# A change to a kernel

A Trainium2 kernel in Tile. Each change is traced through the code before it is run; then its result is given, and at the end why.

## The inputs

From the reference program:

~~~python
D_MODEL = 1024
BATCH = 1
SEQ = 2048
DEPTH = 1
DEC_BATCH = 8
DEC_SEQ = 16
PAST_LEN = 512
CHUNK = 64
HEAD_DIM = 64
N_FOX = 6
N_RWKV = 6
N_MEM = 4
W_FOX = N_FOX * HEAD_DIM
W_RWKV = N_RWKV * HEAD_DIM
W_MEM = N_MEM * HEAD_DIM
D_MIX = W_FOX + W_RWKV + W_MEM
N_MEM_TOK = 256
LORA_W = 32
LORA_A = 32
Q_BLOCK = 128
NORM_EPS = 1e-6
GN_EPS = 64e-5
FOX_COLS = 4 * W_FOX + N_FOX
RWKV_COLS = 4 * W_RWKV + LORA_W + LORA_A
MEM_COLS = 2 * W_MEM
N_IN = FOX_COLS + RWKV_COLS + MEM_COLS
kernel_name = "fox_rwkv7_memxattn_streaming_step"
_drawn_inputs = setup_inputs
def setup_inputs(seed: int = 0) -> dict:
    key = jax.random.key(seed)
    ks = iter(jax.random.split(key, 48))
    def nrm(shape, s=1.0):
        return s * jax.random.normal(next(ks), shape, jnp.float32)
    def gain(shape):
        return 1.0 + 0.05 * nrm(shape)
    return {
        "x_prompt": nrm((BATCH, SEQ, D_MODEL)),
        "x_sample": nrm((DEC_BATCH, DEC_SEQ, D_MODEL)),
        "mem_prompt": nrm((BATCH, N_MEM_TOK, D_MODEL)),
        "cache_fox_k": nrm((DEPTH, DEC_BATCH, PAST_LEN, N_FOX, HEAD_DIM)),
        "cache_fox_v": nrm((DEPTH, DEC_BATCH, PAST_LEN, N_FOX, HEAD_DIM)),
        "cache_fox_logf": jax.nn.log_sigmoid(2.0 + nrm((DEPTH, DEC_BATCH, PAST_LEN, N_FOX))),
        "cache_mem_k": nrm((DEPTH, DEC_BATCH, N_MEM_TOK, N_MEM, HEAD_DIM)),
        "cache_mem_v": nrm((DEPTH, DEC_BATCH, N_MEM_TOK, N_MEM, HEAD_DIM)),
        "state_rwkv": nrm((DEPTH, DEC_BATCH, N_RWKV, HEAD_DIM, HEAD_DIM), 0.3),
        "state_rwkv_shift": nrm((DEPTH, DEC_BATCH, 1, RWKV_COLS)),
        "norm_g": gain((DEPTH, D_MODEL)),
        "w_in": nrm((DEPTH, D_MODEL, N_IN), D_MODEL ** -0.5),
        "fox_q_g": gain((DEPTH, HEAD_DIM)),
        "fox_k_g": gain((DEPTH, HEAD_DIM)),
        "fox_b_f": 2.0 + 0.1 * nrm((DEPTH, N_FOX)),
        "rwkv_mu": jax.random.uniform(next(ks), (DEPTH, RWKV_COLS), jnp.float32, 0.1, 0.9),
        "rwkv_w0": -0.5 + 0.5 * nrm((DEPTH, W_RWKV)),
        "rwkv_w_up": nrm((DEPTH, LORA_W, W_RWKV), 0.3 * LORA_W ** -0.5),
        "rwkv_a0": 0.1 * nrm((DEPTH, W_RWKV)),
        "rwkv_a_up": nrm((DEPTH, LORA_A, W_RWKV), 0.5 * LORA_A ** -0.5),
        "rwkv_k_k": 0.85 + 0.05 * nrm((DEPTH, W_RWKV)),
        "rwkv_k_a": gain((DEPTH, W_RWKV)),
        "rwkv_r_k": 0.1 * nrm((DEPTH, W_RWKV)),
        "rwkv_gn_w": gain((DEPTH, W_RWKV)),
        "rwkv_gn_b": 0.01 * nrm((DEPTH, W_RWKV)),
        "mem_norm_g": gain((DEPTH, D_MODEL)),
        "w_mem_kv": nrm((DEPTH, D_MODEL, 2 * W_MEM), D_MODEL ** -0.5),
        "mem_q_g": gain((DEPTH, HEAD_DIM)),
        "mem_k_g": gain((DEPTH, HEAD_DIM)),
        "w_out": nrm((DEPTH, D_MIX, D_MODEL), D_MIX ** -0.5),
    }
def setup_inputs(seed=0):
    import zlib
    import numpy as np
    out = dict(_drawn_inputs(seed))
    spreads = {}
    factors = {'cache_fox_logf': 3.513,
     'fox_q_g': 21.475,
     'rwkv_k_k': 89.248,
     'rwkv_gn_w': 4.286,
     'rwkv_gn_b': 34.599,
     'mem_q_g': 21.369}
    for name, (base, spread) in spreads.items():
        noise = np.random.default_rng([zlib.crc32(name.encode()), seed]).standard_normal(out[name].shape)
        drawn = base * np.exp(spread * noise) if base else spread * noise
        out[name] = __import__('jax').numpy.asarray(drawn.astype(out[name].dtype))
    for name, factor in factors.items():
        out[name] = (out[name] * factor).astype(out[name].dtype)
    return out
~~~

## The kernel

This version passes the check below. Parts that the changes do not touch are left out, as marked.

~~~python
import collections
import math
from contextlib import ExitStack
import concourse.bass as bass
import concourse.tile as tile
from concourse import mybir
from concourse._compat import with_exitstack
F32 = mybir.dt.float32
F32R = mybir.dt.float32r
BF16 = mybir.dt.bfloat16
AF = mybir.ActivationFunctionType
ALU = mybir.AluOpType
AX = mybir.AxisListType
D = 1024
KC = 8
XKB = 8
# ... lines 17 to 23 stand in the diff
WRAW, WHL = 2, 4
PART = 0.8
XW = -1
XH = 0.98
X0, X3, X1, X2 = 0.02, 0.35, 0.6, 0.8
CUT = ((0, 3, 5, 8), (0, 3, 5, 8), (0, 3, 5, 8), (0, 2, 4, 8))
TP = 2048
NT = 2176
NTT = 17
FQ, FK, FV, FG = 0, 384, 768, 1158
RW = 1542
LORA = RW + 1152
RG = RW + 1216
MQ, MG = 3142, 3398
# ... lines 38 to 41 left out
V_G, V_MG, V_MU, V_W0, V_A0, V_KK, V_KA, V_RK, V_GNW, V_GNB = 0, 8, 16, 29, 32, 35, 38, 41, 44, 47
NV = 50
@with_exitstack
def kernel_body(ctx: ExitStack, tc: tile.TileContext, I: dict, O: dict):
    nc = tc.nc
    V, S, G, PE, SY = nc.vector, nc.scalar, nc.gpsimd, nc.tensor, nc.sync
    VG = G if VGP else V
    def mm(out, lhsT, rhs, start=True, stop=True):
        PE.matmul(out, lhsT, rhs, start=start, stop=stop, skip_group_check=True)
    def tt(e, out, a, b, op):
        e.tensor_tensor(out=out, in0=a, in1=b, op=op)
    def stt(out, a, s, b, op0, op1):
        V.scalar_tensor_tensor(out=out, in0=a, scalar=s, in1=b, op0=op0, op1=op1)
    def ts(e, out, a, s1, s2, op0, op1):
        e.tensor_scalar(out=out, in0=a, scalar1=s1, scalar2=s2, op0=op0, op1=op1)
    def bc(ap, shape):
        while len(ap.shape) < len(shape):
            ap = ap.unsqueeze(len(ap.shape))
        return ap.to_broadcast(shape)
    M, A_, SUB, MAX = ALU.mult, ALU.add, ALU.subtract, ALU.max
# ... lines 62 to 69 left out
    fg_d = dt("fg_d", [384, NT])
    mg_d = dt("mg_d", [256, NT])
# ... lines 72 to 76 left out
    ident = ct("ident", [128, 128])
    SY.dma_start(ident, I["ident"])
    vec = ct("vec", [128, NV])
    SY.dma_start(vec, I["vec"])
    gains = ct("gains", [128, 2, 64])
    bf_b = ct("bf_b", [128, 6])
    SY.dma_start(bf_b, I["fox_b_f"].partition_broadcast(128))
# ... lines 84 to 86 left out
    fl = ct("fl", [128, NTT, 6])
    ncn_c = ct("ncn", [128, 6])
    nck = ct("nck", [128, 6, 16])
    off = ct("off", [128, 16, 6])
# ... lines 91 to 99 left out
    with ExitStack() as p1:
        c1 = pools(p1, "c1")
        rv = pools(p1, "rv")
        sm = pools(p1, "sm", bufs=2)
# ... lines 104 to 118 left out
        for dst, src, s1, s2 in ((HW0, V_W0, 0.5, 0.0), (HA0, V_A0, 0.5, 0.0), (NKK, V_KK, -1.0, 0.0),
                                 (HKK, V_KK, 0.5, 0.0), (HKA, V_KA, 0.5, 0.0), (OHKA, V_KA, -0.5, 1.0),
                                 (GW5, V_GNW, 0.5, 0.0), (GB5, V_GNB, 0.5, 0.0)):
# ... lines 122 to 143 left out
        pj = pools(p1, "pj", bufs=3, space=bass.MemoryType.PSUM)
# ... lines 145 to 147 left out
        def wd_load(*parts, src="w_in"):
            where, n = [], 0
            for c0, w in parts:
                if where and where[-1][0] + where[-1][1] == c0:
                    where[-1][1] += w
                else:
                    where.append([c0, w, n])
                n += w
            key = (src, *parts)
            kept = split.get(key)
            if kept is None and src == "w_in":
                split[key] = dt(f"w{len(split)}_d", [256, 8 * n])
            hl = [[], []]
            for j, k0 in enumerate(range(0, KC, 4)):
                both = ws.tile([128, 2, 4, 256], F32R, tag="hl", name="w")
                flat = both.rearrange("p a k c -> p (a k c)")[:, :8 * n]
                hi, lo = (flat[:, 4 * n * a:4 * n * (a + 1)].rearrange("p (k c) -> p k c", c=n) for a in range(2))
                if kept is not None:
                    SY.dma_start(flat.bitcast(F32), kept[128 * j:128 * j + 128])
                else:
                    raw = ws.tile([128, 4, 256], F32, tag="w", name="wraw", bufs=WRAW)[:, :, :n]
                    for c0, w, o in where:
                        SY.dma_start(raw[:, :, o:o + w], I[src][128 * k0:128 * (k0 + 4), c0:c0 + w].rearrange("(k p) c -> p k c", p=128))
                    S.copy(hi, raw)
                    tt(G, lo, raw, hi.bitcast(F32), SUB)
                    if key in split:
                        SY.dma_start(split[key][128 * j:128 * j + 128], flat.bitcast(F32))
                hl[0].append(hi)
                hl[1].append(lo)
            return hl
        def proj_d(hl, c, m, xk, off, n):
            out = pj.tile([128, 512], F32, tag="pj", name="pjd")
            for k in range(KC):
                for a, b in ((0, 0), (0, 1), (1, 0)):
                    mm(out[:m, :n], hl[a][k // 4][:, k % 4, c:c + m], xk[k][:, b, off:off + n],
                       start=(k == 0 and a + b == 0), stop=(k == KC - 1 and a == 1))
            return out
        def spans(tok0, off, n):
            a = min(max(512 - off, 0), n)
            return [(o, m, t) for o, m, t in ((0, a, tok0 + off), (a, n - a, TP)) if m]
        def prep_x(tok0, n, xtok, xT, gcol, tiles=None, between=lambda: None):
            nt = n // 128
            first = n == 640
            ssq = sm.tile([128, 2, 8], F32, tag="ssq", name="ssq")
            rsq = sm.tile([128, 8], F32, tag="rsq", name="rsq")
            rb = xs_.tile([128, 512], F32, tag="rb", name="rb")
            rb4 = sm.tile([128, 512], F32, tag="nsq", name="rb4", bufs=1) if first else None
            xk, raws = [], []
            for t0, t1 in ((0, 2), (2, 5)) if first else ((0, nt),):
                c0, c1 = 128 * t0, 128 * t1
                if first:
                    m = c1 - c0
                    sqs = [rv.tile([128, 8, 256], F32, tag="gm", name="xsq", bufs=2)] if not t0 else [
                        rv.tile([128, 5, 384], F32, tag="gm", name="xsq", bufs=2), rv.tile([128, 3, 384], F32, tag="su", name="xsq2")]
                    pq = ps.tile([128, 512], F32, tag="ra", name="pq")
                    if not t0:
                        threes = [ws.tile([128, 2, 4, 256], F32, tag="hl", name="xraw").rearrange("p x a b -> p (x a b)")[
# ... lines 205 to 207 left out
                    for j, k in enumerate((0, 3, 6, 7)):
                        for a, w, r0 in spans(tok0, c0, m):
                            SY.dma_start(threes[j][:, :, c0 + a:c0 + a + w],
                                         xT[128 * k:128 * (k + threes[j].shape[1]), r0:r0 + w].rearrange("(k p) t -> p k t", p=128))
                    for k in range(KC):
                        sq = sqs[k // 5 if t0 else 0][:, k % 5 if t0 else k, :]
# ... lines 214 to 216 left out
                    for t in range(t1 - t0):
                        mm(pq[:, t:t + 1], sqs[0][:, 0, 128 * t:128 * t + 128], one1, start=t == 0)
                    rsqrt_small(rsq[:, t0:t1], pq[:, 0:t1 - t0], t1 - t0, 1.0 / D, EPS)
                else:
                    for t in range(t0, t1):
                        r0 = tok0 + 128 * t
                        for j in range(2):
                            xt = xs_.tile([128, 512], F32, tag="xraw", name="xt", bufs=3)
                            SY.dma_start(xt, xtok[r0:r0 + 128, 512 * j:512 * j + 512])
                            S.activation(xt, xt, AF.Square, accum_out=ssq[:, j, t:t + 1])
                    tt(V, ssq[:, 0, :nt], ssq[:, 0, :nt], ssq[:, 1, :nt], A_)
                    rsqrt_small(rsq[:, t0:t1], ssq[:, 0, t0:t1], t1 - t0, 1.0 / D, EPS)
                pb = (ps if first else pj).tile([128, 512], F32, tag="ra" if first else "pj", name="pb")
                for t in range(t0, t1):
                    mm(pb[:, 128 * t - c0:128 * t - c0 + 128], rsq[:, t:t + 1].to_broadcast([128, 128]), ident)
                cuts = [(rb, 0, c0, min(c1, 512))] + ([(rb4, 512, 512, 640)] if c1 > 512 else [])
                for r_, o, a, b in cuts:
                    S.copy(r_[:, a - o:b - o], pb[:, a - c0:b - c0])
                for k in range(KC):
                    if not t0:
                        xk.append(tiles[k] if tiles else xs_.tile([128, 2, 640], F32R, tag="xk", name="xk", bufs=XKB))
                        if not first:
                            raws.append(xs_.tile([128, 512], F32, tag="xraw", name="xraw", bufs=3))
                            SY.dma_start(raws[k][:, :n], xT[128 * k:128 * (k + 1), tok0:tok0 + n])
                    raw, hl = raws[k], xk[k]
                    for r_, o, a, b in cuts:
                        stt(raw[:, a:b], raw[:, a:b], vec[:, gcol + k:gcol + k + 1], r_[:, a - o:b - o], M, M)
                    S.copy(hl[:, 0, c0:c1], raw[:, c0:c1])
                    tt(G if k % 2 else V, hl[:, 1, c0:c1], raw[:, c0:c1], hl[:, 0, c0:c1].bitcast(F32), SUB)
# ... lines 246 to 261 stand in the diff
                if it == 3:
                    S.copy(sho[:m, ci, 8:9], out[:m, npr - 1:npr])
                if off + n > 512:
                    sp = out[:m, npr:n].rearrange("p (s t) -> p s t", t=16)
                    S.copy(sho[:m, ci, 0:8], sp[:, :, 15])
                    xss = (rv if key in "gv" else rw).tile([128, 128], F32, tag="xssk" if key == "l" else "xss" + key, name="xss" + key, bufs=3)
                    x3 = xss[:m, :].rearrange("p (s t) -> p s t", t=16)
                    S.activation(x3[:, :, 1:16], sp[:, :, 0:15], AF.Identity, scale=mu)
                    G.tensor_copy(x3[:, :, 0], shp[:m, ci, :])
                    stt(x3, sp, om, x3, M, A_)
# ... lines 272 to 290 stand in the diff
                for j in range(2):
                    tmp = rw.tile([32, 512], F32, tag=("e1", "e3")[j], name="ltmp")[:, :n]
                    S.activation(tmp, src[32 * j:32 * j + 32, :n], AF.Identity if j else AF.Tanh)
                    hi = LW[0:32, j, off:off + n]
                    V.tensor_copy(hi, tmp)
                    V.tensor_copy(LW[64:96, j, off:off + n], hi.bitcast(F32))
                    tt(V, LW[32:64, j, off:off + n], tmp, hi.bitcast(F32), SUB)
        state = {"n": 0}
        quarters = [(0, 0), (1, 1), (0, 1), (1, 0)]
        def at(h, a=0):
            return slice(64 * (h ^ a), 64 * (h ^ a) + 64)
        def per_head(sq, nt):
# ... lines 303 to 307 left out
            r = sm.tile([128, 8], F32, tag="inv", name="inv")[:, :2 * nt]
            V.tensor_copy(r, pss[:, :2 * nt])
            return r
        def spread(out, r, nt):
            n = 2 * nt
            pt = ps.tile([128, 512], F32, tag="ra", name="spt")
            PE.transpose(pt[0:n, 0:128], r, ident)
            rr = sm.tile([8, 128], F32, tag="spr", name="spr", bufs=1)[:n]
# ... lines 316 to 320 left out
        def rwkv_in(p, k, r, v, g, sample, tok0):
# ... lines 322 to 328 left out
            col = lambda base: vh[:, base + p:base + p + 1]
# ... lines 330 to 353 left out
            wc = sm.tile([128, 8], F32, tag="wc", name="wc")
# ... lines 355 to 359 left out
            ts(G, e5, e3, col(HKA), col(OHKA), M, A_)
            tt(G, e5, k, e5, M)
# ... lines 362 to 408 left out
        def rwkv_mid(p, sample, n, nch, tok0, ar, xtb, xd, gm, wc, gt, bv, bk, v):
# ... lines 410 to 465 left out
            turn = lambda to, src, h: mm(to, src, ident[at(h), at(h)])
# ... lines 467 to 494 left out
        def rwkv_scan(p, sample, n, nch, tok0, ar, xtb, gm, bt, wc, gt, bv, su):
            ch3 = lambda ap: ap.rearrange("p (c t) -> p c t", t=64)
            if sample:
# ... lines 498 to 501 left out
                for c in range(nch):
                    sc = ps.tile([128, 8, 64], F32, tag="sc", bufs=2, name="sc")
                    pp_, pS = (sc[:, a:a + 4, :].rearrange("p a b -> p (a b)") for a in (0, 4))
# ... lines 505 to 519 left out
                    for h in range(2):
                        rr = at(h)
                        w = sm.tile([128, 4, 64], F32, tag="w4", name="w4b", bufs=1)
                        tt(V, w[rr], sS[rr, c, h, :, :], bc(wc[rr, 4 * c:4 * c + 4], [64, 4, 64]), M)
                        tt(V, so[rr, c], w[rr], pS[rr].rearrange("p (s v) -> p s v", v=64), A_)
# ... lines 525 to 530 left out
                return p, sample, n, nch, tok0, gt, bv, py, so
# ... lines 532 to 552 left out
            pS = ps.tile([128, 8, 64], F32, tag="sc", bufs=2, name="sc")
            for c in range(8):
                for h in range(2):
                    mm(pS[at(h), c, :], bt[:, h, c, :], uv[:, h, c, :], start=c == 0)
# ... lines 557 to 562 left out
            for c in range(8):
                states.append(cur)
                mm(pS[:, c, :], AD[:, c, :], cur, start=False)
                dst = st[:, c, :]
                stt(dst, cur, wc[:, c:c + 1], pS[:, c, :], M, A_)
# ... lines 568 to 571 left out
            G.tensor_copy(ST[:, p, :], cur)
            return p, sample, n, nch, tok0, gt, bv, py, None
        def rwkv_out(p, sample, n, nch, tok0, gt, bv, py, so):
# ... lines 575 to 587 left out
            tt(V, bv, bv, gt, M)
            SY.dma_start(o_d[384 + 128 * p:384 + 128 * (p + 1), tok0:tok0 + n], bv)
            if sample:
                for c in range(2):
                    pt = pg.tile([128, 512], F32, tag="gr", bufs=2, name="pst")
                    for s in range(4):
                        PE.transpose(pt[0:64, 128 * s:128 * s + 128], so[:, c, s, :], ident)
                    sst = rv.tile([64, 4, 2, 64], F32, tag="gm", name="sst", bufs=2)
# ... lines 596 to 608 stand in the diff
        def targets(what, t, nt):
            if what in "KV":
                return [rows(x, t, nt) for x in ((mk_d, O["mk_p"]) if what == "K" else (mv_d, O["mv_p"]))]
            r = [rows({"q": q_d, "k": k_d, "v": v_d, "m": mq_d}[what], t, nt)]
            if what in "kv":
                r.append(rows(O[f"f{what}_s"], 0, 1) if t == 16 else rows(O[f"f{what}_p"], t, nt))
            return r
        def normed(o_, whats):
            nt, nh = o_.shape[1], o_.shape[2]
            sq = sm.tile([128, 8, 64], F32, tag="nsq", name="nsq", bufs=1)[:, :nt * nh]
            s4 = sq.rearrange("p (t h) d -> p t h d", h=nh)
            S.activation(s4, o_, AF.Square)
            r_ = sm.tile([128, 8], F32, tag="nr", name="nr")[:, :nt * nh]
# ... lines 622 to 627 left out
            for j, w in enumerate(whats):
                tt(G, o_[:, :, n * j:n * j + n], s4[:, :, n * j:n * j + n],
                   GAIN[w].unsqueeze(1).unsqueeze(1).to_broadcast([128, nt, n, 64]), M)
        def put(out, parts, t0):
            nt, n = out.shape[1], len(parts)
            o_ = sm.tile([128, 512], F32, tag="qk", name="qk")[:, :128 * nt * n].rearrange("p (t c) -> p t c", t=nt)
            h4 = lambda ap: ap.rearrange("p t (h d) -> p t h d", d=64)
            whats = [w for w, _ in parts]
            S.copy(o_, out)
            n = sum(GAIN[w] is not None for w in whats)
            if n:
                normed(h4(o_[:, :, :128 * n]), whats[:n])
            spans_ = [(0, 2, parts[0])] if len(parts) == 2 and parts[1] == (whats[0], parts[0][1] + 128) else [
                (j, 1, x) for j, x in enumerate(parts)]
            for j, m, (w, c) in spans_:
                for dst in targets(w, t0, nt):
                    SY.dma_start(dst[:, :, c:c + 128 * m], o_[:, :, 128 * j:128 * (j + m)])
# ... lines 645 to 652 stand in the diff
                for t in range(m):
# ... lines 654 to 674 stand in the diff
                th = sm.tile([128, 512], F32, tag="gth", name="gth")[:, :nb]
                S.activation(th, out[:, :nb], AF.Tanh, scale=0.5)
                stt(th, th, 1.0, out[:, :nb], A_, M)
# ... lines 678 to 695 stand in the diff
                raw = xs_.tile([128, 512], F32, tag="xraw", name="craw", bufs=3)[:, :src.shape[1]]
                SY.dma_start(raw, src)
                S.copy(dst, raw)
            stt(centre, bones.bitcast(F32), -1.0 / 64, ident, M, A_)
            SY.dma_start(seqm, I["seqm"])
            SY.dma_start(first16, I["first16"])
            for j, n in enumerate(("w_up", "a_up")):
                raw = xs_.tile([128, 512], F32, tag="xraw", name="uraw", bufs=3)[0:32, 0:384]
                SY.dma_start(raw, I[n])
                S.copy(WUP[0:32, j, :], raw)
                S.copy(WUP[32:64, j, :], WUP[0:32, j, :].bitcast(F32))
                tt(V, WUP[64:96, j, :], raw, WUP[0:32, j, :].bitcast(F32), SUB)
        def forget():
            tri = sm.tile([128, 2, 128], F32, tag="nsq", name="tri", bufs=1)
            SY.dma_start(tri, I["tri"])
            tl = sm.tile([128, 512], F32, tag="gth", name="forget")
            lf, *w = (tl[:, 102 * j:102 * j + 102] for j in range(4))
            flf = fl.rearrange("p t h -> p (t h)")
# ... lines 714 to 731 left out
            mm(pc[:, 96:192], one1.to_broadcast([128, 128]), lf[:, 0:96])
# ... lines 733 to 735 left out
            V.memset(off[:, 0, :], 0.0)
            for t in range(1, 16):
                tt(V, off[:, t, :], off[:, t - 1, :], tot[:, t - 1, :], A_)
            tt(V, nck.rearrange("p h t -> p t h"), pc[:, 0:96].rearrange("p (t h) -> p t h", h=6), off, A_)
# ... lines 740 to 742 left out
            PE.transpose(pn[0:96, 0:128], nck.rearrange("p h t -> p (h t)"), ident)
            nr = sm.tile([96, 2, 128], F32R, tag="w4", name="nr", bufs=1)
            S.copy(nr[:, 0], pn[0:96, 0:128])
            tt(V, nr[:, 1], pn[0:96, 0:128], nr[:, 0].bitcast(F32), SUB)
            on = sm.tile([96, 128], F32, tag="nsq", name="on", bufs=1)
# ... lines 748 to 751 left out
        def memory_x():
# ... lines 753 to 755 left out
            memx.extend(prep_x(0, 256, I["mem"], I["memT"], V_MG, tiles))
        def last_columns():
            V.memset(sho[64:128, 12, :], 0.0)
            for c0 in range(0, 13, 4):
                cn = min(4, 13 - c0)
                pt = ps.tile([128, 512], F32, tag="ra", name="psh")
                for c in range(cn):
                    PE.transpose(pt[0:9, 128 * c:128 * c + 128], sho[:, c0 + c, :], ident)
                shr = sm.tile([128, 512], F32, tag="gth", name="shr")[0:9]
                S.copy(shr[:, :128 * cn], pt[0:9, :128 * cn])
                for a, m, to in (((0, 512, 512 * (c0 // 4)),), ((0, 512, 512),), ((0, 128, 1024), (128, 384, 1216)),
                                 ((0, 64, 1152),))[c0 // 4]:
                    for src, rr in ((O["rh_s"], slice(0, 8)), (O["rh_p"], slice(8, 9))):
                        SY.dma_start(src[:, to:to + m], shr[rr, a:a + m])
        waiting, scanned, scols = [], [], []
        def finish():
            if waiting:
                scanned.append(rwkv_scan(*rwkv_mid(*waiting.pop())))
        def output():
            while scanned:
                rwkv_out(*scanned.pop())
        for it in range(4):
            samp = it == 0
# ... lines 779 to 803 stand in the diff
                if (it, p) in SAMP:
                    output()
                    finish()
                    q = SAMP.index((it, p))
                    waiting.append(rwkv_in(q, *scols[q], True, TP))
                if (it, p) == (3, 2):
                    last_columns()
                mine = others[CUT[it][p]:CUT[it][p + 1]]
                for j, f in enumerate(mine):
                    if j == min(OUT, len(mine) - 1):
                        output()
                    if it == 3 and p == 2:
                        if j == FIN:
                            finish()
                        if j == MX:
                            memory_x()
                        if j >= len(mine) - 2:
# ... lines 821 to 827 stand in the diff
        for p in range(3):
            PE.transpose(pt[0:64, 128 * p:128 * p + 128], ST[:, p, :], ident)
        sst = rv.tile([64, 6, 64], F32, tag="gm", name="sstp", bufs=2)
        S.copy(sst, pt[0:64, 0:384].rearrange("p (h k) -> p h k", k=64))
        SY.dma_start(O["rs_p"].rearrange("h v k -> v h k"), sst)
    with ExitStack() as p2:
        lt = pools(p2, "lt", bufs=2)
# ... lines 835 to 842 left out
        qb_ = pools(p2, "qb", bufs=PMB, space=bass.MemoryType.PSUM)
# ... lines 844 to 846 left out
        negm = c2t("negm", [128, 3, 128])
        SY.dma_start(negm, I["negm"])
        NB = c2t("NB", [128, 4, 6, 16])
        for qb in range(4):
            tt(V, NB[:, qb], nck, bc(off[:, 4 * qb, :], [128, 6, 16]), A_)
        mneg = c2t("mneg", [128, 512], BF16)
        G.memset(mneg, 0.0)
        S.copy(mneg[:, 384:512], negm[:, 0, :])
        idr = c2t("idr", [128, 128], F32R)
        S.copy(idr, ident)
        twos = c2t("twos", [128, 128])
        for j in range(4):
            jj = slice(32 * j, 32 * j + 32)
            ts(V, twos[jj].rearrange("p (a b) -> p a b", b=32), ident[jj, jj].unsqueeze(1).to_broadcast([32, 4, 32]), 2.0, None,
               M, ALU.bypass)
        turnm = [c2t(f"turnm{j}", [128, 4, 64], F32R) for j in range(4)]
        for x in turnm:
            G.memset(x.bitcast(F32), 0.0)
        taken = [0, 0]
        cl = lt.tile([48, 512], F32, tag="ob", name="cl")
        SY.dma_start(cl, I["clf"])
        one48 = lt.tile([48, 512], F32, tag="ob", name="one48")
# ... lines 869 to 876 left out
        def split_keys(k1, k2, src, n):
            src = src[:, :n]
            S.copy(k1[0:64, :n], src)
            S.copy(k2[0:64, :n], src)
            tt(V, k2[64:128, :n], src, k1[0:64, :n].bitcast(F32), SUB)
            G.memset(k1[64:128, :n].bitcast(F32), 0.0)
        def turned_in(src, n):
            t_ = c2.tile([128, 4, 128], F32, tag="tok", name="tok", bufs=3)[:, :n // 128]
            SY.dma_start(t_, src.rearrange("(t p) c -> p t c", p=128))
            pt = qa.tile([128, 512], F32, tag="pt", bufs=PTB, name="pt")
            for t in range(n // 128):
                PE.transpose(pt[:, 128 * t:128 * t + 128], t_[:, t, :], ident)
# ... lines 889 to 909 left out
        def mem_keys(U, hp):
            cs = slice(128 * hp, 128 * hp + 128)
            def step():
# ... lines 913 to 918 left out
                for h in range(2):
                    split_keys(k1[h], k2[h], pt[64 * h:64 * h + 64], 256)
                    G.memset(k1[h][64:65].bitcast(F32), 1.0)
                U["K1"], U["K2"] = [k1], [k2]
            return [step]
        def queries(U, q, qsrc, qb, hp, fox):
            s_ = "" if fox else "m"
            q["mr"] = turnm[2 * (not fox) + taken[fox] % 2]
            taken[fox] += 1
            def load():
                pt = turned_in(qsrc, 512)
                if fox:
# ... lines 931 to 936 left out
                for h in range(2):
                    src = pt[64 * h:64 * h + 64]
                    S.copy(q["Q1"][h][0:64], src)
                    S.copy(q["Q2"][h][64:128], src)
                    tt(V, q["Q2"][h][0:64], src, q["Q1"][h][0:64].bitcast(F32), SUB)
                    G.memset(q["Q1"][h][64:128].bitcast(F32), 1.0)
                q["mx"] = wk.tile([128, 2, 4, qb + 1 if fox else 1], F32, tag="mx" + s_, name="mx", bufs=1 + fox)
            def fox_max(h, t, c0, nk):
                n = min(512, nk - c0)
                pm = (qb_.tile([128, 512], F32, tag="pm", name="pm", bufs=PMB) if hp or qb else
                      qa.tile([128, 512], F32, tag="pt", bufs=PTB, name="pm"))
# ... lines 948 to 961 left out
            def negate():
                mx = q["mx"][:, :, :, 0]
                if fox and qb:
# ... lines 965 to 967 left out
                for h in range(2):
                    if fox:
                        ts(V, q["mr"][:, :, 32 * h], mx[:, h], off[:, 4 * qb, 2 * hp + h:2 * hp + h + 1], -1.0, A_, M)
# ... lines 971 to 973 left out
                pr = qa.tile([128, 512], F32, tag="pt", bufs=PTB, name="pr")
# ... lines 975 to 979 left out
            if fox:
                for t in range(4):
                    nk = 128 * (4 * qb + t + 1)
# ... lines 983 to 987 left out
        def attend(U, q, qb, hp, fox, gsrc, dst):
            last = 4 * qb + 4 if fox else 2
            P, R = {}, {}
            c0_ = lambda kt: 128 * max(0, kt - 4 * qb) if fox else 0
            def scores(kt, h):
                c0 = c0_(kt)
                k1, k2 = (U[x][kt // 4][h][:, 128 * (kt % 4):128 * (kt % 4) + 128] for x in ("K1", "K2"))
# ... lines 995 to 1004 stand in the diff
                    if c0:
                        G.tensor_copy(R["z"][:, h, :c0], P[0, h][:, :c0])
                    tt(G, R["z"][:, h, c0:], P[0, h][:, c0:], P_[:, c0:], A_)
                elif kt:
                    tt(V if ZE[kt % len(ZE)] == "V" else G, R["z"][:, h, c0:], R["z"][:, h, c0:], P_[:, c0:], A_)
            def values(kts):
                if kts[0] == 0:
                    R["po"] = (qc if fox else qa).tile([128, 512], F32, tag="po" if fox else "pt", name="po", bufs=POB if fox else PTB)
                po = R["po"]
                for kt in kts:
                    c0 = c0_(kt)
                    for h in range(2):
                        mm(po[64 * h:64 * h + 64, c0:], U["vt"][kt // 4][:, kt % 4, h, :], P[kt, h][:, c0:],
                           start=kt == 0, stop=kt == last - 1)
                if kts[-1] == last - 1:
                    R["ob"] = lt.tile([128, 512], F32, tag="ob", name="ob")
                    S.copy(R["ob"], po)
                    if dst is None:
                        R["pd"] = qa.tile([128, 512], F32, tag="pt", bufs=PTB, name="pd")
                        for h in range(2):
                            mm(R["pd"][64 * h:64 * h + 64], one1.to_broadcast([128, 64]), R["z"][:, h])
            groups = [list(range(k, min(k + GRP, last))) for k in range(0, last, GRP)]
            def step(i):
                if i < len(groups):
                    for kt in groups[i]:
                        for h in range(2):
                            scores(kt, h)
                if i >= LAG:
                    values(groups[i - LAG])
            def ending():
                rb, gt = (lt.tile([128, 512], F32, tag=t_, name=t_, bufs=1) for t_ in ("rb2", "gt"))
                SY.dma_start(gt, gsrc)
                V.reciprocal(rb, R["pd"])
                tt(G, R["ob"], R["ob"], gt, M)
                stt(R["ob"], rb, 0.5, R["ob"], M, M)
                U["ob"] = R["ob"]
            def sums():
                rb = R["rb"] = lt.tile([128, 512], F32, tag="rb2", name="rb2", bufs=1)
                zs = wk.tile([128, 32], F32, tag="zs", name="zs")
                for h in range(2):
                    V.transpose(rb, R["z"][:, h])
                    V.tensor_reduce(out=zs[:, 16 * h:16 * h + 16], in_=rb.rearrange("p (a b) -> p a b", b=32), op=A_, axis=AX.X)
                pz = qa.tile([128, 512], F32, tag="pt", bufs=PTB, name="pz")
                mm(pz[:, 0:32], twos, zs)
                rc = wk.tile([32, 2, 32], F32, tag="rc", name="rc")
                V.reciprocal(rc[:, 0], pz[0:32, 0:32])
                V.transpose(rc[:, 1], rc[:, 0])
                rd = dt("rd", [2, 512], bufs=2)
                SY.dma_start(rd.rearrange("h (a b) -> (h a) b", b=32), rc[:, 1])
                for h in range(2):
                    SY.dma_start(rb[64 * h:64 * h + 64], rd[h].partition_broadcast(64))
# ... lines 1056 to 1062 stand in the diff
        def sample(fox, hp):
            nk = 512 if fox else 256
            qsrc, ckT, cv, gsrc = (q_d, I["cfkT"], I["cfv"], fg_d) if fox else (mq_d, I["cmkT"], I["cmv"], mg_d)
            nkt, nall = nk // 128, nk + 128 * fox
            cs = slice(128 * hp, 128 * hp + 128)
            R, st = {}, {}
            def load():
                m = big("sC")
                R["gt"], R["vn"] = m[:, 0:128], m[:, 128:256]
                SY.dma_start(R["gt"], gsrc[cs, TP:NT])
                if fox:
# ... lines 1074 to 1080 left out
                if fox:
                    SY.dma_start(qt[:, 1, :], k_d[TP:NT, cs])
                pt = qa.tile([128, 512], F32, tag="pt", bufs=PTB, name="pt3")
                for j in range(1 + fox):
                    PE.transpose(pt[:, 128 * j:128 * j + 128], qt[:, j, :], ident)
                R["qk"] = m[:, 512:768].rearrange("p (a b) -> p a b", b=128)
                S.copy(R["qk"][:, 0:1 + fox, :], pt[:, 0:128 + 128 * fox].rearrange("p (a b) -> p a b", b=128))
            def masked(h):
                rr = slice(64 * h, 64 * h + 64)
                D = R["D", h] = big("sD")
                qm = R["qm"] = D[:, 0:128]
                G.memset(qm, 0.0)
# ... lines 1093 to 1102 left out
            def soft(h):
                hh, rr = 2 * hp + h, slice(64 * h, 64 * h + 64)
                pS = qb_.tile([128, 512], F32, tag="pm", name="pS3", bufs=PMB)
                for sp in range(4):
                    mm(pS[32 * sp:32 * sp + 32, :nk], R["qm"][:, 32 * sp:32 * sp + 32], R["ck"][:, sp])
                sb = R["sb"] = R["D", h][:, 640:1280]
                st = wk.tile([128, 4], F32, tag="st3", name="st3")
                if fox:
                    V.tensor_tensor_reduce(out=sb[:, 0:512], in0=pS, in1=R["nbp"][:, h, :], scale=1.0, scalar=-3.0e38,
# ... lines 1112 to 1114 left out
                    ts(V, dg, ident, ncn_c[:, hh:hh + 1], None, M, ALU.bypass)
                    mm(pN[:, 0:128], R["qk"][rr, 0, :], R["qk"][rr, 1, :], stop=False)
                    mm(pN[:, 0:128], one1.to_broadcast([128, 128]), dg, start=False)
                    V.tensor_tensor_reduce(out=sb[:, 512:640], in0=pN[:, 0:128], in1=negm[:, 1, :], scale=1.0,
                                           scalar=st[:, 0:1], op0=A_, op1=MAX, accum_out=st[:, 1:2])
                    src = sb
                else:
                    V.tensor_reduce(out=st[:, 1:2], in_=pS[:, :nk], op=MAX, axis=AX.X)
                    src = pS[:, :nk]
                ts(V, st[:, 2:3], st[:, 1:2], -1.0, None, M, ALU.bypass)
                S.activation(sb[:, :nall], src, AF.Exp, bias=st[:, 2:3], accum_out=st[:, 3:4])
                V.reciprocal(st[:, 3:4], st[:, 3:4])
                ts(V, sb[:, :nall], sb[:, :nall], st[:, 3:4], None, M, ALU.bypass)
            def turn(h):
                PT = R["PT", h] = R["D", h][:, 1280:1920].rearrange("p (a b) -> p a b", b=128)
                for g0 in range(0, nall // 128, 4):
                    gn = min(4, nall // 128 - g0)
                    pt = qa.tile([128, 512], F32, tag="pt", bufs=PTB, name="pt3b")
                    for t in range(gn):
                        PE.transpose(pt[:, 128 * t:128 * t + 128], R["sb"][:, 128 * (g0 + t):128 * (g0 + t) + 128], ident)
                    S.copy(PT[:, g0:g0 + gn, :], pt[:, :128 * gn].rearrange("p (a b) -> p a b", b=128))
            def values():
                po = qa.tile([128, 512], F32, tag="pt", bufs=PTB, name="po3")
# ... lines 1138 to 1147 left out
            def out():
                r0 = 128 * hp + (0 if fox else 768)
# ... lines 1150 to 1154 left out
        def unit(U, hp, qb, fox):
            cs, qs = slice(128 * hp, 128 * hp + 128), slice(512 * qb, 512 * qb + 512)
            r0 = 128 * hp + (0 if fox else 768)
# ... lines 1158 to 1170 left out
        def project(W, ks, t, xsrc, dst):
            n = len(ks)
            ts_ = slice(128 * t, 128 * t + 128)
# ... lines 1174 to 1187 left out
                py = qa.tile([128, 512], F32, tag="pt", bufs=PTB, name="py")
# ... lines 1189 to 1196 left out
        def project_last(W, held):
            ys, ohs = {}, {}
            def load(j):
                y = big("y2").rearrange("p (t c) -> p t c", t=2)
                r0 = 1536 + 256 * j
                SY.dma_start(y, y_d[r0:r0 + 256].rearrange("(t p) c -> p t c", p=128))
                ys[j] = y
            def rows_in(t):
                ot = lt.tile([128, 5, 128], F32, tag="ot", name="ot", bufs=1)[:, 0:2]
                ts_ = slice(1536 + 128 * t, 1664 + 128 * t)
# ... lines 1207 to 1210 left out
            def split():
                ohs["held"] = hl = lt.tile([128, 2, 5, 128], F32R, tag="oh", name="oh")[:, :, 0:4]
                src = held["ob"].rearrange("p (t c) -> p t c", t=4)
# ... lines 1214 to 1218 left out
                py = qa.tile([128, 512], F32, tag="pt", bufs=PTB, name="py")
# ... lines 1220 to 1237 left out
        for fox, n in ((True, 3), (False, 2)):
# ... lines 1239 to 1261 left out
        at, mix = 0, []
# ... lines 1263 to 1285 left out
        mix.sort(key=lambda x: x[:3])
# ... lines 1287 to 1292 left out
_TICK = 10240 / 3
# ... lines 1294 to 1316 left out
def _columns(off, dims, memo={}):
    key = (off, tuple(map(tuple, dims)))
    if key not in memo:
        at = [off]
# ... lines 1321 to 1328 left out
def _touched(i):
    r = []
    for w, aps in ((0, i.ins), (1, i.outs)):
        for s in aps:
# ... lines 1333 to 1335 left out
            t, dims, off = ap.tensor, [list(x) for x in ap.ap], ap.offset
# ... lines 1337 to 1342 left out
            else:
# ... lines 1344 to 1350 left out
                if c0 + cols >= n:
                    rows, c0, cols = rows + (c0 + cols) // n, 0, n - 1
                r.append((w, t.name, None, (r0, r0 + rows + 1), (1 << c0 + cols + 1) - (1 << c0)))
    return r
class _Op:
    def __init__(self, i, eng):
# ... lines 1357 to 1362 left out
        if eng == "PE":
            x, w = ins[:2]
            wide = str(i.ins[0].dtype) == "dt.float32"
# ... lines 1366 to 1387 left out
        wide = sum(k > 1 and "SB" in space(a) for k, a in zip(sizes, ins))
# ... lines 1389 to 1479 left out
class _Array:
    def __init__(self):
        self.shape, self.free, self.base, self.last, self.turned, self.cells = None, {}, 0, -1e9, -1e9, {}
# ... lines 1483 to 1494 left out
    def run(self, c, ready):
# ... lines 1496 to 1506 left out
        t0, t1 = s / _TICK, (s + max(own, 1)) / _TICK
# ... lines 1508 to 1517 left out
        self.before = before = [sorted({node[j] for k in m for j in deps[k]} - {x}) for x, m in enumerate(nodes)]
# ... lines 1519 to 1534 left out
        self.after = [sorted({q for n in used[x] for q in over.get(pool[n], ())}) for x in range(count)]
        self.spent = [self.length([self.cost[k] for k in m], e) for m, e in zip(nodes, of)]
        self.below, gate = [0] * count, {}
# ... lines 1538 to 1557 left out
        at, rank = 0, []
# ... lines 1559 to 1565 left out
def _schedule(p, rank, stay, loose=()):
# ... lines 1567 to 1573 left out
    released, alive, pooled, wire, base, order, why = {}, set(), {}, 0, 0, [], [[] for _ in nodes]
# ... lines 1575 to 1593 left out
    while len(order) < count:
# ... lines 1595 to 1597 left out
        for e, xs in cand.items():
            b = None
            for x in xs:
# ... lines 1601 to 1603 left out
                if e == "PE":
                    c = cost[nodes[x][0]]
                    s, key = array.starts(c, r)
# ... lines 1607 to 1670 left out
        for j, at in why[x]:
            late[j] = min(late[j], late[x] - (at - start[j]))
    return total, start, late
def _arrange(nc, tc, pools):
# ... lines 1675 to 1685 left out
    at = {}
# ... lines 1687 to 1689 left out
    out, part = [], []
    for i in list(nc.cur_bb.bb.instructions):
        if "Boundary" in type(i).__name__:
            out += sorted(part, key=lambda x: at[x.name]) + [i]
            part = []
# ... lines 1695 to 1710 left out
def _layout(a):
# ... lines 1712 to 1736 left out
    cols = [a["norm_g"][0].reshape(8, 128).T, a["mem_norm_g"][0].reshape(8, 128).T,
# ... lines 1738 to 1747 left out
    it, tt = np.meshgrid(i % 64, i % 64, indexing="ij")
# ... lines 1749 to 1765 left out
def _build(arrays):
# ... lines 1767 to 1769 left out
    ins = {n[3:]: nc.dram_tensor(n, v.shape, _mybir.dt.from_np(v.dtype), kind="ExternalInput").ap()
# ... lines 1771 to 1781 left out
~~~

## The check

Each version is built for the chip and then run in the instruction-level simulator with its race detector on. The run must end, and the outputs must be finite and agree with the reference within bounds. A version can fail by a data race, a semaphore race, a deadlock, NaN or inf, wrong values, a read of memory that it has not written, or a refusal by the build. The simulator fills memory that was never written with NaN and refuses most reads of bytes that still belong to an earlier tile. Tile gives a tile its slot at its first write; tiles of one tag take their slots in the order in which the code first writes them, while other ready work may be reordered; a deadlock over slots is found when the kernel is built. The race detector takes semaphore waits and drains, with what follows from them, as order. Queue order serves between TensorE's matmuls and transposes, except in the row-tile case below; on another engine it does not order a compute instruction's write after an earlier compute instruction's read, whatever the distance. It also counts as data races, when nothing orders them, two engines on one PSUM bank and 32-partition quadrant, reads included; two matmuls from different row tiles of one tiling mode into one bank and quadrant; and two Pool instructions in which different Q7 cores both read or both write the same 16 partitions, the cores being counted from each operand's start partition. A wait on an engine's compute instruction covers its earlier compute instructions. Most reads of SBUF or PSUM bytes last written under another tensor's name are refused, padding included.

## Change 1, to the kernel above

~~~diff
--- before.py
+++ after.py
@@ -17,7 +17,7 @@
 VGP = 0
 FIN = 1
 MX = 0
-ZE = "GGV"
+ZE = "G"
 OUT = 1
 SAMP = ((0, 2), (1, 2), (2, 2))
 PMB, PSB, PB, ZB, GRP, LAG, NKB, BIG, POB, PTB = 2, 2, 15, 2, 4, 1, 4, 7, 1, 3
@@ -246,16 +246,14 @@
                 if not t0:
                     between()
             return xk
-        def shifted(hl, c, m, ci, xk, blocks, it, key, extra=0, tok0=0):
+        def shifted(source, m, ci, blocks, it, key):
             xs = (rv if key in "gv" else rw).tile([128, 513], F32, tag="xsk" if key == "l" else "xs" + key, name="xs" + key,
                                                    bufs=2 if key in "gv" else 1)
             G.tensor_copy(xs[:m, 0:1], carry[:m, ci:ci + 1])
             mu, om = vec[:m, V_MU + ci:V_MU + ci + 1], omu[:m, ci:ci + 1]
             xss = None
             for off, n in blocks:
-                out = proj_d(hl, c, m + extra, xk, off, n)
-                if extra:
-                    forget_cols(out[64:70, :n], spans(tok0, off, n))
+                out = source(off, n)
                 npr = min(512 - off, n)
                 S.activation(xs[:m, off + 1:off + npr + 1], out[:m, :npr], AF.Identity, scale=mu)
                 stt(xs[:m, off:off + npr], out[:m, :npr], om, xs[:m, off:off + npr], M, A_)
@@ -272,19 +270,13 @@
             if it < 3:
                 G.tensor_copy(carry[:m, ci:ci + 1], xs[:m, 512:513])
             return xs[:m, 0:512], xss
-        def forget_cols(src, where):
-            n = sum(x[1] for x in where)
-            sb = sm.tile([128, 512], F32, tag="gth", name="fsb")[64:70, :n]
-            S.copy(sb, src)
-            pt = pj.tile([128, 512], F32, tag="pj", name="pf")
-            for t in range(n // 128):
-                PE.transpose(pt[:, 6 * t:6 * t + 6], sb[:, 128 * t:128 * t + 128], ident[64:70, 64:70])
-            for a, m, r0 in where:
-                t0, t1, nt = a // 128, r0 // 128, m // 128
-                tt(V, fl[:, t1:t1 + nt, :], pt[:, 6 * t0:6 * (t0 + nt)].rearrange("p (t h) -> p t h", h=6),
-                   bf_b.unsqueeze(1).to_broadcast([128, nt, 6]), A_)
-        def lora_in(hl, xk, blocks, it, tok0):
-            xs, xss = shifted(hl, 0, 64, 12, xk, blocks, it, "l", 6, tok0)
+        def lora_in(sb, blocks, it):
+            def turned_(off, n):
+                pt = pj.tile([128, 512], F32, tag="pj", name="plo")
+                for t in range(n // 128):
+                    PE.transpose(pt[0:64, 128 * t:128 * t + 128], sb[:, off // 128 + t, :], ident)
+                return pt
+            xs, xss = shifted(turned_, 64, 12, blocks, it, "l")
             for src, off, n in ((xs, 0, 512), (xss, 512, 128)):
                 if src is None:
                     continue
@@ -596,13 +588,6 @@
                     S.copy(sst, pt[0:64, :].rearrange("p (s h k) -> p s h k", h=2, k=64))
                     for h in range(2):
                         SY.dma_start(O["rs_s"][4 * c:4 * c + 4, 2 * p + h].rearrange("s v k -> v s k"), sst[:, :, h, :])
-        turned = []
-        def after(*step):
-            if turned:
-                f, *args = turned.pop()
-                f(*args)
-            if step:
-                turned.append(step)
         GAIN = {"q": qg8[:, 0, :], "m": qg8[:, 1, :], "k": gains[:, 0, :], "K": gains[:, 1, :], "v": None, "V": None}
         def rows(ap, t0, nt):
             return ap[128 * t0:128 * (t0 + nt)].rearrange("(t p) c -> p t c", p=128)
@@ -645,8 +630,7 @@
         def columns(parts):
             base = {"q": FQ, "k": FK, "v": FV, "m": MQ, "K": 0, "V": 256}
             return [(base[w] + c, 128) for w, c in parts]
-        def wide(parts, xk, nt, t0):
-            hl = wd_load(*columns(parts), src="w_mem" if parts[0][0] in "KV" else "w_in")
+        def token_major(hl, xk, nt, n):
             for a in range(0, nt, 2):
                 m = min(2, nt - a)
                 out = pj.tile([128, 2, 256], F32, tag="pj", name="pjt")
@@ -654,21 +638,21 @@
                     ts_ = slice(128 * (a + t), 128 * (a + t) + 128)
                     for k in range(KC):
                         for x, y in ((0, 0), (0, 1), (1, 0)):
-                            mm(out[:, t], xk[k][:, x, ts_], hl[y][k // 4][:, k % 4],
+                            mm(out[:, t, :n], xk[k][:, x, ts_], hl[y][k // 4][:, k % 4],
                                start=k == 0 and x + y == 0, stop=k == KC - 1 and x == 1)
-                put(out[:, :m], parts, 16 if a == 4 else t0 + a)
-        def narrow(hl, c, part, xk, blocks, tok0):
-            for off, nb in blocks:
-                out = proj_d(hl, c, 128, xk, off, nb)
-                sb = sm.tile([128, 512], F32, tag="gth", name="tsb")[:, :nb]
-                S.copy(sb, out[:, :nb])
-                after(turn, sb, off, nb, part, tok0)
-        def turn(sb, off, nb, part, tok0):
-            pt = pj.tile([128, 512], F32, tag="pj", name="ptok")
-            for t in range(nb // 128):
-                PE.transpose(pt[:, 128 * t:128 * t + 128], sb[:, 128 * t:128 * t + 128], ident)
-            for a, m, r0 in spans(tok0, off, nb):
-                put(pt[:, a:a + m].rearrange("p (t c) -> p t c", c=128), [part], r0 // 128)
+                yield a, m, out[:, :m]
+        def wide(parts, xk, nt, t0):
+            hl = wd_load(*columns(parts), src="w_mem" if parts[0][0] in "KV" else "w_in")
+            for a, m, out in token_major(hl, xk, nt, 256):
+                put(out, parts, 16 if a == 4 else t0 + a)
+        def first_wide(hl, xk, nt, t0):
+            sb = sm.tile([128, 512], F32, tag="gth", name="lsb")[:, :64 * nt].rearrange("p (t c) -> p t c", c=64)
+            for a, m, out in token_major(hl, xk, nt, 198):
+                t = 16 if a == 4 else t0 + a
+                S.copy(sb[:, a:a + m], out[:, :, 128:192])
+                tt(V, fl[:, t:t + m, :], out[:, :, 192:198], bf_b.unsqueeze(1).to_broadcast([128, m, 6]), A_)
+                put(out[:, :, 0:128], [("m", 128)], t)
+            return sb
         def gate(hl, c, dst, xk, blocks, tok0):
             for off, nb in blocks:
                 out = proj_d(hl, c, 128, xk, off, nb)
@@ -678,18 +662,16 @@
                 for a, m, r0 in spans(tok0, off, nb):
                     SY.dma_start(dst[:, r0:r0 + m], th[:, a:a + m])
         def pair(xk, blocks, tok0, *two):
-            at = lambda w, c: {"f": FG, "g": MG, "m": MQ}[w] + c
+            at = lambda w, c: {"f": FG, "g": MG}[w] + c
             hl = wd_load(*((at(w, c), 128) for w, c in two))
             for j, (w, c) in enumerate(two):
-                if w == "m":
-                    narrow(hl, 128 * j, (w, c), xk, blocks, tok0)
-                else:
-                    gate(hl, 128 * j, (fg_d if w == "f" else mg_d)[c:c + 128], xk, blocks, tok0)
-        def constants():
+                gate(hl, 128 * j, (fg_d if w == "f" else mg_d)[c:c + 128], xk, blocks, tok0)
+        def norm_gains():
             for dst, a, b in ((qg8, "fox_q_g", "mem_q_g"), (gains, "fox_k_g", "mem_k_g")):
                 SY.dma_start(dst[:, 0, :], I[a].partition_broadcast(128))
                 SY.dma_start(dst[:, 1, :], I[b].partition_broadcast(128))
             ts(V, qg8, qg8, 0.125, None, M, ALU.bypass)
+        def constants():
             mg, mG = (x.rearrange("p a b -> p (a b)") for x in (maskG, I["maskG"]))
             for dst, src in ((bones, I["bones"]), (mg, mG), (reset[:, 0:512], I["reset"][:, 0:512]),
                              (reset[:, 512:640], I["reset"][:, 512:640])):
@@ -779,25 +761,29 @@
             tok0, n = 512 * it, 640 if samp else 512
             blocks = [(0, 256), (256, 384)] if samp else [(0, 512)]
             lora = []
-            xk = prep_x(tok0, n, I["x"], I["xT"], V_G, between=lambda: lora.append(wd_load((LORA, 64), (FV + 384, 6))))
-            lora_in(*lora, xk, blocks, it, tok0)
+            xk = prep_x(tok0, n, I["x"], I["xT"], V_G, between=lambda: lora.append(wd_load((MQ + 128, 128), (LORA, 64), (FV + 384, 6))))
+            nt, t0 = n // 128, 4 * it
+            if not it:
+                norm_gains()
+            lsb = first_wide(*lora, xk, nt, t0)
             if not it:
                 constants()
+            lora_in(lsb, blocks, it)
             if it == 3:
                 forget()
-            nt, t0 = n // 128, 4 * it
             others = [lambda p=p: wide(p, xk, nt, t0) for p in (
                 (("q", 0), ("q", 128)), (("q", 256), ("m", 0)), (("k", 0), ("k", 128)), (("v", 0), ("v", 128)),
                 (("k", 256), ("v", 256)))]
             others += [lambda p=p: pair(xk, blocks, tok0, *p) for p in (
-                (("m", 128), ("f", 0)), (("f", 128), ("f", 256)), (("g", 0), ("g", 128)))]
+                (("f", 0), ("f", 128)), (("f", 256), ("g", 0)), (("g", 128),))]
             for p in range(3):
                 finish()
                 cols = {}
                 for two in ((("k", RW + 384, 3), ("r", RW, 0)), (("v", RW + 768, 6), ("g", RG, 9))):
                     hl = wd_load(*((c0 + 128 * p, 128) for _, c0, _ in two))
                     for j, (key, _, ci) in enumerate(two):
-                        cols[key] = shifted(hl, 128 * j, 128, ci + p, xk, blocks, it, key)
+                        cols[key] = shifted(lambda off, n, hl=hl, j=j: proj_d(hl, 128 * j, 128, xk, off, n), 128, ci + p,
+                                            blocks, it, key)
                 waiting.append(rwkv_in(p, *(cols[x][0] for x in "krvg"), False, tok0))
                 if samp:
                     scols.append([cols[x][1] for x in "krvg"])
@@ -821,7 +807,6 @@
                             w = "KV"[j - len(mine) + 2]
                             wide(((w, 0), (w, 128)), memx, 2, 0)
                     f()
-        after()
         finish()
         output()
         pt = ps.tile([128, 512], F32, tag="ra", name="pst")
@@ -995,10 +980,11 @@
                 pS = qc.tile([128, 512], F32, tag="pS", name="pS", bufs=PSB)
                 mm(pS[:, c0:], k2, q["Q2"][h][:, c0:], stop=False)
                 mm(pS[:, c0:], k1, q["Q1"][h][:, c0:], start=False)
-                if fox and kt >= 4 * qb:
-                    tt(V, pS[:, c0:c0 + 128], pS[:, c0:c0 + 128], negm[:, 2, :], A_)
                 P_ = P[kt, h] = lp.tile([128, 512], F32, tag="P", name="P", bufs=PB)
                 S.activation(P_[:, c0:], pS[:, c0:], AF.Exp, bias=NB[:, qb, 2 * hp + h, kt:kt + 1] if fox else 0.0)
+                if fox and kt >= 4 * qb:
+                    G.affine_select(out=P_[:, c0:c0 + 128], in_=P_[:, c0:c0 + 128], pattern=[[1, 128]],
+                                    compare_op=ALU.is_ge, fill=0.0, base=0, channel_multiplier=-1)
                 if kt == 1:
                     if not h:
                         R["z"] = lp.tile([128, 2, 512], F32, tag="z", name="z", bufs=ZB)
@@ -1056,7 +1042,7 @@
                 R["gt"] = lt.tile([128, 512], F32, tag="gt", name="gt", bufs=1)
                 SY.dma_start(R["gt"], gsrc)
             def out():
-                tt(V, R["ob"], R["ob"], R["rb"], M)
+                tt(G, R["ob"], R["ob"], R["rb"], M)
                 tt(G, R["ob"], R["ob"], R["gt"], M)
                 SY.dma_start(dst, R["ob"])
             return [lambda i=i: step(i) for i in range(len(groups) + LAG)], [ending] if dst is None else [sums, out]
~~~

### Trace

1. The hunks in order.
   - `ZE = "G"` puts every `z` add for kt ≥ 2 on Pool.
   - `shifted` takes a `source(off, n)` callback.
   - `forget_cols` goes. `lora_in` transposes a token-major `sb` into a `pj` tile.
   - `after`/`turned` go. `wide` is split into `token_major` plus `put`.
   - `first_wide` makes m columns 128..255, the LoRA columns and the forget columns. `narrow`/`turn` go.
   - `pair` handles only gates. `norm_gains` leaves `constants`.
   - The main loop loads 198 columns first, and `others` is regrouped.
   - The final `after()` goes.
   - In `scores` the additive mask before Exp becomes `G.affine_select` after Exp.
   - In `out` one multiply moves from Vector to Pool.

2. `ZE[kt % 1]` is always "G". The adds read `R["z"]` and `P_`, both SBUF tiles, so Pool may do them. kt = 1 was already on `G`. This closes.

3. Weight load: parts (3270,128), (2694,64), (1152,6) are not contiguous, so there are three DMAs at o = 0, 128, 192 and n = 198. `flat` uses 8·198 = 1584 of 2048 columns, and `raw[:, :, :198]` is fully written. On it = 0 `split[key]` becomes a [256, 1584] DRAM tensor, written in two halves of 128 rows; later trips read the same halves. Closed by `split[key] = dt(f"w{len(split)}_d", [256, 8 * n])`.

4. `token_major` with n = 198: does the second token tile damage the first in one bank? t = 0 runs all 24 products, then t = 1 starts. The Trainium skill's PSUM page says that `first_mm` clears bits and not data, and the t = 0 group is finished by then. Output columns 0..197 and 256..453 stay within 512. The rhs is [128,198] and the lhsT [128,128]. This closes.

5. Token indices: it = 0 has nt = 5, giving a = 0, 2, 4 with t = 0, 2, 16 and m = 2, 2, 1. it = 1 gives t = 4, 6; it = 3 gives t = 12, 14. All 17 rows of `fl` are therefore written before `forget()`, which still follows at it = 3. Each add has shapes [128,m,6] on all three operands, only one of them in PSUM. This closes.

6. `put(out[:, :, 0:128], [("m", 128)], t)`: n = 1, and `o_` is [128, m, 128]. `spans_` takes the single-part branch, and the target is `mq_d` columns 128..255. `GAIN["m"]` reads `qg8[:, 1, :]`. Is it written early enough? `norm_gains()` stands before `first_wide` on it = 0, with both DMAs and the 0.125 scaling. This closes.

7. `lsb` is an `sm` tile of tag "gth", with 64·5 = 320 of 512 columns written by the copies at a = 0, 2, 4. `lora_in` reads `sb[:, off // 128 + t, :]`: block (0,256) takes 0, 1 and block (256,384) takes 2, 3, 4. Could another "gth" tile take the slot and wait in a cycle? Between the write and the last read stand only `constants()`, whose printed lines use "xraw", and the second `put`, which uses "qk", "nsq" and "nr". The tag has two slots. No cycle appears.

8. The transpose takes [128,64] to `pt[0:64, 128 columns]` with the full `ident`. `shifted` then reads only `out[:64, :n]`, n = 256, 384 or 512, all written. In the second block npr = 256, so `sp` is columns 256..383, the sample tile. This closes.

9. Moved reads: `LW` and `WUP` keep their roles, and `constants()` now precedes `lora_in`. Hidden lines of `constants` and of `normed` cannot be inspected. The printed names need nothing later.

10. `others` still has eight entries, as every `CUT` row ends in 8. `pair(..., ("g",128))` loads 3526..3653, and N_IN is 3654. f 0/128/256, g 0/128, m 0 (in `wide`) and m 128 (in `first_wide`) are each produced once for each of the four trips. The lambda for `shifted` binds `hl` and `j` by default and is called at once. Removing `after` drops only the deferred transposes of `narrow`; no printed caller remains.

11. `affine_select`: the value is j − p for query column j and key row p, kept when ≥ 0. `pS` has keys on partitions, so a key after its query is filled with 0. That is the causal mask, in place on SBUF by Pool, before `z` and `values` read `P_`. At c0 = 128·(kt − 4qb) the 128 columns are exactly the diagonal tile. The mask is right, and Tile's tracking orders activation, select, add and matmul.

12. What does Exp now see above the diagonal? Formerly `negm[:, 2, :]` pushed those scores down first. Now `S.activation(P_[:, c0:], pS[:, c0:], AF.Exp, ...)` runs on raw future scores. The shift is the row maximum from `fox_max`. Its body is left out, but `mneg` is zero except `mneg[:, 384:512] = negm[:, 0, :]`, a mask for the last 128 keys of a row, so the maximum appears to be over causal keys only. Nothing then bounds a future score by it.

13. Sizes: q and k are normalised to length 8 and q carries 0.125·21.475, so a score is about 171.8·cos, with standard deviation near 21.5. The forget bias favours future keys: gate logits near 2 ± 1 give about 0.18 per position, so about 23 at key 127. For query 0 of the prompt the causal maximum is its own score s00. The largest of 127 future scores with bias is near 68. Fp32 Exp overflows above 88.7, so s00 below about −21 is enough, roughly 17 percent per head. Over six heads, with queries 1 and 2 added, some overflow is more likely than not.

14. Does the inf survive? The select writes fill 0.0 over those elements, so `z` and `po` should never see it, provided that the select is a true selection and not a product. The Trainium skill does not say. The final outputs could thus stay finite, yet an inf would stand in `P_` on the way, where the earlier additive mask prevented it.

15. `tt(G, R["ob"], R["ob"], R["rb"], M)` reads SBUF tiles only. `rb` is filled by the two partition-broadcast DMAs for both halves before it. The next Pool multiply uses the same partitions per core. This closes.

16. Weighing: the projection rewrite, the slots, the `fl` rows and the mask geometry hold. The one open fault is Exp before masking: with `fox_q_g` scaled by 21.475, future scores on early queries can pass 88 above the causal maximum, giving an inf in `P_` on the way. It depends on the drawn values and on whether an intermediate inf counts, since the select should erase it. The forecast leans towards a non-finite value met at the fox Exp, with passing a close second.

Verdict before the run: it produces NaN or inf (chance of passing: 45 in 100).

### Result

The version produced NaN or inf.

~~~text
NonfiniteError: dt.float32@pS_14163_set:[[512, 128], [1, 512]]_acted has 3 nonfinite elements, 0.00457763671875%
~~~

## Trying a fix

Steps 12 to 14 found it: the "acted" `pS` in the message is the fox Exp on unmasked future scores. Its 3 nonfinite elements are 0.00458% of 128 × 512, so `c0` is 0. The Pool select must come before Exp, on an SBUF copy.

~~~diff
--- before.py
+++ after.py
@@ -982,8 +982,11 @@
                 mm(pS[:, c0:], k1, q["Q1"][h][:, c0:], start=False)
                 P_ = P[kt, h] = lp.tile([128, 512], F32, tag="P", name="P", bufs=PB)
-                S.activation(P_[:, c0:], pS[:, c0:], AF.Exp, bias=NB[:, qb, 2 * hp + h, kt:kt + 1] if fox else 0.0)
+                src = pS
                 if fox and kt >= 4 * qb:
+                    src = P_
+                    S.copy(P_[:, c0:], pS[:, c0:])
                     G.affine_select(out=P_[:, c0:c0 + 128], in_=P_[:, c0:c0 + 128], pattern=[[1, 128]],
-                                    compare_op=ALU.is_ge, fill=0.0, base=0, channel_multiplier=-1)
+                                    compare_op=ALU.is_ge, fill=-1.0e30, base=0, channel_multiplier=-1)
+                S.activation(P_[:, c0:], src[:, c0:], AF.Exp, bias=NB[:, qb, 2 * hp + h, kt:kt + 1] if fox else 0.0)
                 if kt == 1:
                     if not h:
~~~

On a diagonal tile, future entries become -1e30 before Exp and give 0; causal entries keep their fp32 values. Columns past the diagonal are already causal. Tile orders copy, select and in-place Exp on `P_`, with no new tile or slot. The added ScalarE copy changes what the left-out scheduler arranges. The other risk is a second fault hidden behind the stop. Both seem smaller than the fault closed. Chance of passing: 82 in 100.

The patched version was refused by the build.

~~~text
ValueError: max() iterable argument is empty
  line 1278, in kernel_body: _arrange(nc, tc, pools)
  line 1664, in _arrange: prog = _program(nc)
  line 1405, in _program: cost = [_Op(i, e) for i, e in zip(ins, eng)]
  line 1350, in __init__: n = max(_free(list(a.ap)) for a in aps)
~~~

### A second try, on top of the first

The build stopped before any run, so the first cause is untested; its patch fell short. `_arrange` costs every instruction in `_Op`, and `max(_free(list(a.ap)) for a in aps)` met one whose `aps` is empty. The change as first written passed this step with `fill=0.0`. The patch added three things: a ScalarE copy and an in-place activation, forms used elsewhere in the kernel, and `fill=-1.0e30`. So the nonzero fill is the likely trigger, probably through an extra instruction that loads the constant and has no operand pattern. A fill of 0.0 before Exp is no cure, since Exp turns 0.0 into 1 and not 0, and the `NB` bias can lift it further. A repair must mask before Exp with an ordinary instruction. A Pool `tensor_tensor` add of `negm[:, 2, :]` on the SBUF copy does so and keeps the mask off Vector.

~~~diff
--- before.py
+++ after.py
@@ -986,6 +986,5 @@
                     src = P_
                     S.copy(P_[:, c0:], pS[:, c0:])
-                    G.affine_select(out=P_[:, c0:c0 + 128], in_=P_[:, c0:c0 + 128], pattern=[[1, 128]],
-                                    compare_op=ALU.is_ge, fill=-1.0e30, base=0, channel_multiplier=-1)
+                    tt(G, P_[:, c0:c0 + 128], P_[:, c0:c0 + 128], negm[:, 2, :], A_)
                 S.activation(P_[:, c0:], src[:, c0:], AF.Exp, bias=NB[:, qb, 2 * hp + h, kt:kt + 1] if fox else 0.0)
                 if kt == 1:
~~~

The add has three SBUF operands of [128, 128] and a form that the kernel already issues on Pool, so `_Op` should cost it. It applies the mask that the passing version added on Vector, before Exp, so future scores cannot overflow. Each Pool core keeps to its own partitions. What remains is the order chosen by the left-out scheduler and any fault in the projection rewrite that the earlier stops hid. Chance of passing: 84 in 100.

The patched version passed the check.

The run confirms that masking before Exp cures the overflow (the patched version was not run on a chip). It does not prove that the nonzero fill caused the refusal, which the try guessed from left-out lines of `_Op`. "The Pool select must come before Exp" is too strong: the passing patch has no select. "A repair must mask before Exp" is too strong as well: a cap on the scores before Exp, with the select kept after it, could also keep Exp finite. It gives up `affine_select` and adds a ScalarE copy, but keeps the mask off Vector. No other printed Exp needs mending.

## Why change 1 failed

The deciding rule comes from the check and the message: an inf in an activation's output fails, even if later overwritten. Before the change, the additive `negm[:, 2, :]` mask on `pS` lowered the future scores ahead of Exp.

The refusal of the first try bears on that patch alone: `_Op` needs an operand pattern to cost an instruction.

Whether a chip is harmed is unclear: a true select would erase the inf.

The trace in hindsight. The forecast was right, and steps 12 and 13 decided it. Their numbers hold on recount: 8·8·0.125·21.475 = 171.8, and an eighth of it is 21.5; 68 + 21 passes 88.7.

Step 9 is false where it says "Hidden lines of `constants`": the function is fully printed, across the diff and the kernel, and only part of `normed` is left out. Step 7 miscounts on the first trip, the one that runs `constants()`: there a is 0, 2 and 4, so the `put` after the last write of `lsb` is the third, not the second. Its tags are the same, so the conclusion stands.

Step 12 rested on the unseen body of `fox_max`. Step 14 rested on a guess about how the select treats an inf. The result settles step 16's doubt whether an intermediate inf counts: it does, at the activation's output. The patched version passes with the rest of the change in place, so the run bears out the projection rewrite that step 16 accepted.

To carry over. When a mask moves from before an Exp to after it, check whether the subtracted maximum covers the masked scores; if it covers only the kept ones, bound the largest masked score, bias included and less that maximum, against fp32's Exp limit of about 88.7.
